# A change to a kernel

A Trainium2 kernel in raw Bass. Each change is traced through the code before it is run; then its result is given, and at the end why.

## The inputs

From the reference program:

~~~python
D_MODEL = 1024
BATCH = 1
SEQ = 512
DEPTH = 2
GRID_W = 64
CTX_LEN = 256
HEAD_DIM = 64
N_Q_HEADS = 8
N_KV_HEADS = 2
GQA_GROUP = N_Q_HEADS // N_KV_HEADS
ATTN_WIDTH = N_Q_HEADS * HEAD_DIM
KV_WIDTH = N_KV_HEADS * HEAD_DIM
CONV_GROUPS = 4
CONV_WIDTH = CONV_GROUPS * 64
CONV_K = 3
FOURIER_GROUPS = 4
FOURIER_GROUP_DIM = 64
FOURIER_WIDTH = FOURIER_GROUPS * FOURIER_GROUP_DIM
N_BRANCHES = 3
D_FF = 4 * D_MODEL
Q_BLOCK = 128
ROPE_THETA = 10000.0
ROPE_HALF = HEAD_DIM // 2
EPS = 1e-6
N_MOD = 6
OFF_B = 0
OFF_C = OFF_B + CONV_WIDTH
OFF_X = OFF_C + CONV_WIDTH
OFF_F = OFF_X + CONV_WIDTH
OFF_Q = OFF_F + FOURIER_WIDTH
OFF_K = OFF_Q + ATTN_WIDTH
OFF_V = OFF_K + KV_WIDTH
OFF_G = OFF_V + KV_WIDTH
IN_WIDTH = OFF_G + N_BRANCHES * D_MODEL
N_EVEN = (DEPTH + 1) // 2
N_ODD = DEPTH // 2
CONF_WIDTH = D_MODEL // 2
CONF_KERNEL = 31
LRU_WIDTH = D_MODEL // 2
LRU_HEADS = 8
LRU_HEAD_DIM = LRU_WIDTH // LRU_HEADS
LRU_CONV = 4
LRU_C = 8.0
AB_OUT = CONF_WIDTH + LRU_WIDTH
def setup_inputs(seed=0):
    out = dict(first_inputs(seed))
    for name, value in second_inputs(seed + 1).items():
        if name != "x":
            out[name + "_2"] = value
    return out
def setup_inputs(seed=0):
    import zlib
    import numpy as np
    out = dict(_drawn_inputs(seed))
    spreads = {}
    factors = {'ctx': 2.874,
     'g_q': 8.0,
     'g_k': 8.0,
     'conf_ln_b_2': 3.896,
     'lru_b_a_2': 22.341,
     'lru_b_x_2': 8.0}
    for name, (base, spread) in spreads.items():
        noise = np.random.default_rng([zlib.crc32(name.encode()), seed]).standard_normal(out[name].shape)
        drawn = base * np.exp(spread * noise) if base else spread * noise
        out[name] = __import__('jax').numpy.asarray(drawn.astype(out[name].dtype))
    for name, factor in factors.items():
        out[name] = (out[name] * factor).astype(out[name].dtype)
    return out
~~~

## The kernel

This version passes the check below. Parts that the changes do not touch are left out, as marked.

~~~python
import itertools
from contextlib import ExitStack
import numpy as np
import concourse.bass as bass
from concourse import mybir
F32 = mybir.dt.float32
F32R = mybir.dt.float32r
ALU = mybir.AluOpType
ACT = mybir.ActivationFunctionType
AX_X = mybir.AxisListType.X
P = 128
D = 1024
KB = D // P
SEQ = 512
CTX = 256
DEPTH = 2
HEAD = 64
N_HEADS = 8
N_MOD = 6
FF = 4096
FF2 = 2816
EPS = 1e-6
R = 4
TILE = KB * P
LEAD = 3
FFN_GROUPS = ((0, 8), (8, 8), (16, 6))
FFN_TILES = sum(2 * n + KB for _, n in FFN_GROUPS)
KT_ALL = (SEQ + CTX) // P
Z_B, Z_C, Z_X, Z_F, Z_Q, Z_K = 0, 2, 4, 6, 8, 12
FIRST = 2 * KB
FIRST_AGAIN = {14: 4, 15: 5}
HALF_GROUPS = {(0, "ctx"): (0, 8, 16), (0, "main"): (1, 0, 0), (1, "main"): (1, 0, 0)}
MOD_STEPS = tuple((i, k, s) for i in range(N_MOD) for k in range(KB) for s in range(2 if i < 2 else 1))
MOD_AT = tuple(u for u in range(60) for _ in range(2 if u % 16 == 4 else 1))
MOD_BUFFERS = 3
assert len(MOD_STEPS) == len(MOD_AT)
def mod_last(i, k):
    return max(n for n, (a, b, _) in enumerate(MOD_STEPS) if (a, b) == (i, k))
FRONT = (Z_F, Z_F + 1, Z_K, Z_Q, "dft", Z_Q + 1, "mix", Z_Q + 2, Z_Q + 3,
         Z_C, Z_X, Z_B, Z_C + 1, Z_X + 1, Z_B + 1, Z_K + 1)
HEAD_BLOCKS = (Z_K, Z_Q, Z_Q + 1, Z_Q + 2, Z_Q + 3)
M_ORDER = (6, 7, 0, 1, 2, 3, 4, 5)
CONF_WIDTH = 31
QK_ORDER = (0, 4, 1, 5, 2, 6, 3, 7)
WARM, WARM_MIXED, WARM_POST = (4, 2, 8), (0, 2, 11), (2, 2, 11)
TAP_STEPS = 6
DVE_TAPS = (0,) + tuple(range(4 * TAP_STEPS + 1, CONF_WIDTH))
# ... lines 48 to 53 stand in the diff
def tap_at(b, j, i):
    return divmod((4 * b + j) * TAP_STEPS + i, 32)
def mix_tiles(stream):
    return 2 if stream == "main" else 1
def fill_tiles(layer, stream):
    of, g0, n = HALF_GROUPS[layer, stream]
    out = []
    for i in range(16):
        out.append(("gate", i))
        for g in range(g0 + n * i // 16, g0 + n * (i + 1) // 16):
            out += [("mod", 2 * g), ("mod", 2 * g + 1)]
        if i % 4 == 3:
            out.append(("branch", i // 4))
    return out
def vector_columns():
    cols, at = {}, 0
    for name, n in (
        ("c", 8), ("c_ctx", 8), ("b_mod0", 48), ("b_mod1", 48),
        ("g1_0", 8), ("g1_1", 8), ("g2_0", 8), ("g2_1", 8),
        ("w_conv0", 6), ("w_conv1", 6), ("gq0", 1), ("gq1", 1), ("gk0", 1), ("gk1", 1),
        ("pre_mix0", 8), ("pre_mix1", 8), ("post_mix0", 8), ("post_mix1", 8),
        ("pre_ffn0", 8), ("pre_ffn1", 8), ("post_ffn0", 8), ("post_ffn1", 8),
        ("ab_b", 16), ("conf_w", 31 * 4), ("conf_b", 4), ("ln_g", 4), ("ln_b", 4),
        ("lru_w", 16), ("lru_b", 4), ("lru_ba", 4), ("lru_bx", 4), ("lru_lam", 4),
        ("ml_b", 16), ("ml_bg", 1), ("head_g", 8),
    ):
        cols[name] = (at, n)
        at += n
    return cols, at
VCOL, N_VCOL = vector_columns()
def plan():
    steps, at = [], 0
    def add(kind, n, layer=0, stream="main"):
        nonlocal at
        steps.append((kind, layer, stream, at))
        at += n
    def block(layer, stream):
        if (layer, stream) == (0, "main"):
            add("norm1", 0, layer, stream)
            add("roots", 0, 1, "ctx")
        add("front", 15 + mix_tiles(stream), layer, stream)
        add("attn", len(fill_tiles(layer, stream)), layer, stream)
        add("merge", 12, layer, stream)
        add("w_o", 8, layer, stream)
        if (layer, stream) == (0, "ctx"):
            add("x_roots", 0)
        add("norm2", 0, layer, stream)
        add("ff", 64, layer, stream)
    add("mod", FIRST)
    add("norm1", 0, 0, "ctx")
    block(0, "ctx")
    block(0, "main")
    add("kv_norm1", 2, 1, "main")
    block(1, "main")
    add("pre_mix", 0, 0)
    add("ab", AB_TILES)
    add("mix_out", 8, 0)
    add("post_mix", 0, 0)
    add("pre_ffn", 0, 0)
    add("ffn", FFN_TILES, 0)
    add("post_ffn", 0, 0)
    add("ml_in", 10)
    add("mlstm", 15)
    add("mix_out", 8, 1)
    add("post_mix", 0, 1)
    add("pre_ffn", 0, 1)
    add("ffn", FFN_TILES, 1)
    add("post_ffn", 0, 1)
    return steps, at
def stream_tiles(w):
# ... lines 124 to 177 left out
    for kind, layer, stream, at in plan()[0]:
# ... lines 179 to 183 left out
        elif kind == "front":
            for block in FRONT:
                if block == "dft":
                    dft()
                elif block == "mix":
                    mix(SEQ if stream == "main" else CTX)
                else:
                    cols(w["w_in"][layer], block * P, 1)
# ... lines 192 to 294 left out
    def now(self, sem, more=0):
        n = self.n.get(id(sem), 0) + more
        if self.i is not None and id(sem) in self.per:
# ... lines 298 to 300 left out
    def next(self, sem, n=1):
# ... lines 302 to 312 left out
def build(nc, ws, vecs, mats, ropes, x_in, ctx_in, bv_in, out, upto=None):
# ... lines 314 to 317 left out
    with ExitStack() as stack:
        def sb(name, shape, dt=F32):
            return stack.enter_context(nc.sbuf_tensor(name, shape, dt))
        def sem(name):
            return stack.enter_context(nc.semaphore(name))
# ... lines 323 to 358 left out
        ring = stack.enter_context(nc.psum_tensor("ring", [P, R, SEQ], F32))
# ... lines 360 to 446 left out
        s_x = sem("residual_ready")
        s_conv = sem("conv_ready")
        s_gate = sem("lru_gates_ready")
        s_gread = sem("lru_gates_read")
        s_rec = sem("recurrent_input_ready")
        s_rec_hi = sem("recurrent_input_upper")
        s_rec_lo = sem("recurrent_input_lower")
        s_ci = sem("conv_input_ready")
        s_columns = [sem(f"conv_columns_loaded{b}") for b in range(4)]
        s_pe_taps = sem("taps_of_tensor_engine_done")
        s_gx = sem("gated_input_ready")
        s_dec = sem("decays_ready")
        s_dec_sq = sem("decays_squared")
        s_one_less = sem("one_less_square_ready")
        s_drive = sem("drive_root_ready")
        s_lru = sem("lru_out_ready")
        s_lru_hi = sem("lru_out_upper")
        s_lru_lo = sem("lru_out_lower")
        s_mean = sem("ln_mean_ready")
        s_cent = sem("ln_centred")
        s_ln_sq = sem("ln_squares_ready")
        s_ln_sum = sem("ln_square_sums_ready")
        s_conv_sum = sem("conv_blocks_added")
        s_ln_sq_sum = sem("ln_squares_added")
        s_ln_root = sem("ln_root_ready")
        s_ln_rstd = sem("ln_rstd_ready")
        s_ln_spread = sem("ln_rstd_spread")
        s_ln = sem("ln_scaled")
        s_conf_hi = sem("conformer_upper")
        s_conf_lo = sem("conformer_lower")
        s_mix_sq = sem("mixed_squares_ready")
        s_mix_sum = sem("mixed_squares_added")
        s_h_sq = sem("residual_squares_ready")
        s_h_sum = sem("residual_squares_added")
        s_h_spread = sem("deferred_rstd_spread")
        s_h_rstd = sem("deferred_rstd_ready")
        s_scaled = sem("first_tiles_scaled")
        s_v_first = sem("first_values_ready")
        s_act = sem("activated")
        s_lam = sem("decay_ready")
        s_row = sem("gate_rows_ready")
        s_col = sem("gate_columns_ready")
        s_row_at = [sem(f"row_at_all_partitions{i}") for i in range(2)]
        s_gated = sem("numerator_gated")
        s_diag = sem("diagonal_ready")
        s_thr = sem("threshold_ready")
        s_normed = sem("head_normed")
        s_qk_hi = sem("qk_upper_ready")
        s_prod = sem("weights_ready")
        s_prod_hi = sem("weights_upper_ready")
        s_den = sem("denominator_ready")
        s_den_sq = sem("denominator_squared")
        s_total = sem("head_total_ready")
        s_acc = sem("squares_summed")
        s_first_hi = sem("first_normed_block_upper")
        s_rstd = sem("rstd_ready")
        s_rspread = sem("rstd_spread")
        s_first_in = [sem(f"first_mod_weights_loaded{t}") for t in range(FIRST)]
        s_first = sem("first_mod_weights_multiplied")
        s_first_rows = sem("first_mod_rows_copied")
        s_first_cols = sem("first_mod_columns_ready")
        s_xc_sq = sem("ctx_squares_ready")
        s_first_shift = sem("first_shift_ready")
        s_x_sq = sem("x_squares_ready")
        s_x_added = sem("x_squares_added")
        s_x_sum = sem("x_squares_summed")
        s_x_root = sem("x_roots_ready")
        s_mod_cols = sem("mod_columns_ready")
        s_mod_in = [sem(f"mod_weights_loaded{i}") for i in range(MOD_BUFFERS)]
        s_mod_read = sem("mod_weights_used")
        s_chunk_sum = sem("mod_products_summed")
# ... lines 518 to 523 stand in the diff
        def x_of(stream):
            return x if stream == "main" else xc
        def first_row(i):
            return ring[:, 2 * i, 0:2 * P]
        def first_rows(i):
            return scr[:, 3 - i, CTX:]
        def two_blocks(buf, b):
            return buf[:, b:b + 2, :].rearrange("p a b -> p (a b)")
        def first_tile(t):
            if t < R:
                return raw[:, t, :]
            if t in FIRST_AGAIN:
                return first_tile(FIRST_AGAIN[t])
            if t < 2 * R:
                return two_blocks(x, 2 * (t - R))
            return two_blocks(z, 2 * (t - 2 * R))
        def first_columns(i):
            return bank[2 + i][:, 0:2 * KB].rearrange("p (j q s) -> p q j s", j=2, s=2)
        bias_rows, bias_columns = scr[0:8, 1, 0:P], bank[2][:, 2 * KB:2 * KB + 8]
        xc_squares = z[:, 12:16, :].rearrange("p a b -> p (a b)")
        x_total = z[:, 0:2, CTX:]
        def x_square(k):
            return x_total if k == 0 else z[:, 2 + 2 * (k % 2):4 + 2 * (k % 2), CTX:]
        def summed(kind, layer, stream):
            return kind in ("roots", "norm2", "post_mix", "post_ffn") or (kind, layer) == ("pre_mix", 0)
        def first_roots(stream):
            return small[:, 56:60] if stream == "main" else small[:, 60:64]
        first_main = first_roots("main")
        CTX_BLOCKS = {**{56 + k: (k,) for k in range(6)}, 62: (6, 7)}
        CTX_LOWS = {**{57 + k: (k,) for k in range(5)}, 62: (5, 6), 63: (7,)}
        def ctx_normed(k):
            return z[:, k // 2 % 2, k % 2 * CTX:(k % 2 + 1) * CTX]
        def ctx_shift(k):
            return mod[:, 1, k:k + 1, 1:2].rearrange("p a b -> p (a b)")
        CTX_K, ctx_k_square = Z_B, z[:, Z_B + 1, :CTX]
        def summed_at(kind, layer, stream):
            return 0 if (kind, layer, stream) == ("roots", 0, "ctx") else 2
        root_cols, rstd_cols = small[:, 48:52], small[:, 52:56]
        def halves(ap):
            return ap.rearrange("p (g m) -> p g m", g=2)
        def by_parity(ap):
            return ap.rearrange("p (m g) -> p g m", g=2)
        def gate_out(i):
            m, branch = M_ORDER[i // 2], i % 2
            return scr[:, m % 2, :] if branch else z[:, m, :]
        def attn_gate(m):
            return z[:, 12 + m if m < 4 else 4 + m, :]
        class Fill:
            def __init__(self, layer, stream, first, shares):
                self.first, self.T, self.layer, self.of = first, length(stream), layer, HALF_GROUPS[layer, stream][0]
                self.tiles = fill_tiles(layer, stream)
                self.places = 2 if stream == "main" else 4
                self.job, self.reader, self.columns = [], [], {}
                n = {"act": 0, "dve": 0}
                def job(by):
                    n[by] += 1
                    self.reader.append((by, n[by]))
                due = None
                for t, (kind, i) in enumerate(self.tiles):
                    if kind != "mod" or i % 2 == 0:
                        self.job.append(len(self.reader))
                        for _ in range(4 if kind == "branch" else 1):
                            job("dve" if kind == "branch" else "act")
                    else:
                        self.job.append(self.job[-1])
                    if due is not None and (kind == "gate" or t == len(self.tiles) - 1):
                        self.columns[t] = (due, len(self.reader))
                        job("dve")
# ... lines 592 to 597 left out
                total = sum(cost[kind] for kind, _ in self.tiles)
                self.ends, at = [0], 0
                for t, (kind, _) in enumerate(self.tiles):
# ... lines 601 to 686 left out
                turns = 0
            for u in range(turns * size, n):
                body(first + u, u, 0)
        def at(ap, block, off):
            if isinstance(off, int):
                return ap[:, block, :]
            return ap[:, bass.ds(off + block, 1), :].rearrange("p o n -> p (o n)")
        @block.sync
        def _(sp):
            sp.dma_start(vec[:, :], vecs).then_inc(s_vec, 16)
            for t in range(FIRST):
                if t in FIRST_AGAIN:
                    sp.wait_ge(s_first, FIRST_AGAIN[t] + 1)
                if t == FIRST - 2:
                    sp.dma_start(raw[:, 0, :], ws[FIRST]).then_inc(loaded[0], 16)
                sp.dma_start(first_tile(t), ws[t]).then_inc(s_first_in[t], 16)
                if t == R - 1:
                    sp.dma_start(mat[:, :], mats).then_inc(s_mat, 16)
                if t == 2 * R - 1:
                    sp.dma_start(xc[:, :, :], ctx_in.rearrange("(k p) t -> p k t", p=P)).then_inc(s_ctx, 16)
                    sp.dma_start(bias_rows, bv_in.rearrange("o (h p) -> (o h) p", p=P)).then_inc(s_bv, 16)
            for u in range(1, R):
                sp.dma_start(raw[:, u, :], ws[FIRST + u]).then_inc(loaded[u], 16)
            sp.wait_ge(s_first, FIRST)
            sp.dma_start(x[:, :, :], x_in.rearrange("(k p) t -> p k t", p=P)).then_inc(s_in, 16)
            def load(t, at_index, after):
                sp.wait_ge(w_ready, after)
                sp.dma_start(raw[:, t % R, :], at_index).then_inc(loaded[t % R], 16)
            def loads(a, b):
                with sp.Fori(0, (b - a) // R, 1) as i:
                    for u in range(R):
                        sp.wait_ge(w_ready, i * R + (a + u - R + 1))
                        sp.dma_start(raw[:, u, :], ws[bass.ds(i * R + (a + u), 1)].rearrange("o p n -> (o p) n"))\
                            .then_inc(loaded[u], 16)
            def mod_load(tile):
                if tile >= MOD_BUFFERS:
                    sp.wait_ge(s_mod_read, mod_last(*divmod(tile - MOD_BUFFERS, KB)) + 1)
                sp.dma_start(mod_weights(tile), ws[n_tiles + tile]).then_inc(s_mod_in[tile % MOD_BUFFERS], 16)
            def shifted_columns(b):
                sp.wait_ge(s_ci, b + 1)
                for s in range(4):
                    for j in range(4):
                        sp.dma_start(conv_columns(b)[32 * s:32 * s + 32, j, 1 + s:], z[32 * j:32 * j + 32, b, 0:SEQ - 1 - s])\
                            .then_inc(s_columns[b], 16)
            mid = -(-ff_main // R) * R
            end = mid + 64
            loads(FIRST + R, mid)
            for t in range(mid, end):
                load(t, ws[t], t - R + 1)
                for tile in range(N_MOD * KB):
                    before = MOD_AT[mod_last(*divmod(tile - MOD_BUFFERS, KB))] if tile >= MOD_BUFFERS else -LEAD - R
                    if t == max(mid, ff_main + before + LEAD + R):
                        mod_load(tile)
            last = n_tiles // R * R
            ab0 = ab_first // R * R
            ab1 = -(-(ab_first + AB_TILES + R) // R) * R
            loads(end, ab0)
            for t in range(ab0, ab1):
                n = t - ab_first
                if n == AB_GAP:
                    sp.wait_ge(w_ready, t - R + 1)
                    sp.sem_inc(loaded[t % R], 16)
                else:
                    if AB_TAPS <= n - R < AB_TILES:
                        sp.wait_ge(tile_done, t + 1)
                    load(t, ws[t], t - R + 1)
                if n in AB_COLUMNS:
                    shifted_columns(AB_COLUMNS.index(n))
# ... lines 755 to 764 stand in the diff
            def split(c, off=0):
                t = c + LEAD
                if isinstance(off, int) and t >= n_tiles:
                    return
                if isinstance(off, int) and t in raw_tiles:
                    act.wait_ge(w_hi_ready, t)
                    act.sem_inc(w_hi_ready, 1)
                    return
                act.wait_ge(loaded[t % R], off * (16 // R) + 16 * ((t - FIRST) // R + 1))
                act.wait_ge(tile_done, off + (t + 1))
                nc.scalar.activation(w_hi[:, t % R, :], raw[:, t % R, :], ACT.Copy).then_inc(w_hi_ready, 1)
            def done(c, off=0):
                act.wait_ge(tile_done, off + (c + 1 + R))
            def begun(at_tile):
                act.wait_ge(post, at_tile + R)
            def squares(src, n, T, residual=False):
                for k in range(n):
                    if residual:
                        act.wait_ge(s_x, C.next(s_x))
                    if k >= 2:
                        act.wait_ge(ss_ready, C.next(ss_ready))
                    nc.scalar.activation(scr[:, k % 2, :T], src(k), ACT.Square).then_inc(sq_ready, 1)
                act.wait_ge(ss_ready, C.next(ss_ready, min(n, 2)))
            def root(ps, T, count):
                nc.scalar.activation(scr[:, 2, :T], ps[:, :T], ACT.Sqrt, bias=eps[:, 0:1], scale=1.0 / count)\
                    .then_inc(root_ready, 1)
            def upper(n, src, dst, bias=None, then=None, first=hi_ready):
                for k in range(n):
                    if k == 4 and then:
                        then()
                    act.wait_ge(t_ready, C.next(t_ready))
                    made = hi_ready if k else first
                    if bias is None:
                        nc.scalar.activation(dst(k), src(k), ACT.Copy).then_inc(made, 1)
                    else:
                        nc.scalar.activation(dst(k), src(k), ACT.Identity, bias=bias(k)).then_inc(made, 1)
            def column_roots(T, cols=root_cols):
                n = T // P
                nc.scalar.activation(cols[:, 0:n].rearrange("p (a b) -> p a b", b=1), banks[:, 0:n, 0:1], ACT.Sqrt,
                                     bias=eps[:, 0:1], scale=1.0 / D).then_inc(root_ready, 1)
            def root_table():
                nc.scalar.activation(unused_root[:, :], eps[:, 0:1], ACT.Sqrt)
            def gain_norm(first, is_summed):
                begun(first)
                if is_summed:
                    act.wait_ge(ss_ready, C.next(ss_ready))
                else:
                    squares(lambda k: x[:, k, :], KB, SEQ, residual=True)
                column_roots(SEQ)
                upper(KB, lambda k: scr[:, k % 4, :], lambda k: h_hi[:, k, :], first=s_first_hi)
            def post_norm(first, mixed):
                if not mixed:
                    root_table()
                act.wait_ge(ss_ready, C.next(ss_ready))
                column_roots(SEQ)
                if mixed:
                    split(first)
            def biased(c, off, o, func, column):
                nc.scalar.activation(o, ring[:, c % R, :], func, bias=column).then_inc(evac, 1)
            def col(name, i, off):
                at0 = VCOL[name][0] + i
                return vec[:, at0:at0 + 1] if isinstance(off, int) else vec[:, bass.ds(off + at0, 1)]
            def ab(first):
                def tile(n, o, func, bias, scale=1.0):
                    c = first + n
                    split(c)
                    done(c)
                    nc.scalar.activation(o, ring[:, c % R, :], func, bias=bias, scale=scale).then_inc(post, 1)
# ... lines 833 to 891 left out
                decays()
                value(9, 2)
                powers()
                gate(10, 2)
                power_squares()
                value(11, 3)
                gate(12, 3)
                act.wait_ge(s_one_less, 4)
                tile(13, z[:, 12, :], ACT.Gelu_apprx_tanh, v("ab_b", 8))
                for b in range(1, 4):
                    tile(AB_GELU + b, z[:, 12 + b, :], ACT.Gelu_apprx_tanh, v("ab_b", 8 + b))
                tap_tile(17)
                drive_roots()
                tap_tile(18)
                lru_upper(0)
                lru_upper(1)
                lru_upper(2)
                tap_tile(19)
                lru_upper(3)
                tap_tile(20)
                for b in range(4):
                    act.wait_ge(s_cent, b + 1)
                    nc.scalar.activation(scr[:, b, :], z[:, 4 + b, :], ACT.Square).then_inc(s_ln_sq, 1)
                split(first + AB_TILES)
                act.wait_ge(s_ln_sum, 1)
                nc.scalar.activation(root_cols, bank[1][:, 0:4], ACT.Sqrt, bias=eps[:, 0:1], scale=1.0 / (4 * P))\
                    .then_inc(s_ln_root, 1)
                nc.scalar.activation(unused_root[:, :], eps[:, 0:1], ACT.Silu)
                for b in range(4):
                    act.wait_ge(s_ln, b + 1)
                    nc.scalar.activation(y_hi[:, b, :], z[:, 4 + b, :], ACT.Silu, bias=v("ln_b", b)).then_inc(act_own, 1)
                    C.next(act_own)
                    nc.scalar.activation(z[:, 4 + b, :], z[:, 4 + b, :], ACT.Silu, bias=v("ln_b", b)).then_inc(s_conf_hi, 1)
            def mix_out(layer, first):
                for u in range(KB):
                    c = first + u
                    if layer or u:
                        split(c)
                    if u == KB - 1:
                        root_table()
                    done(c)
                    if 3 <= u < KB - 1:
                        act.wait_ge(s_mix_sum, 6 * layer + u - 2)
                    nc.scalar.activation(square_at(u, 0, KB - 1), ring[:, c % R, :], ACT.Square).then_inc(s_mix_sq, 1)
                    nc.scalar.activation(z[:, u, :], ring[:, c % R, :], ACT.Copy).then_inc(evac, 1)
            def residual_square(i, k):
                if k >= 3:
                    act.wait_ge(s_h_sum, 7 * i + k - 2)
                nc.scalar.activation(square_at(k, 0), x[:, k, :], ACT.Square).then_inc(s_h_sq, 1)
            def residual_parts(i, first, gain):
                begun(first)
                for k in range(KB):
                    act.wait_ge(s_x, C.next(s_x))
                    nc.scalar.activation(h_hi[:, k, :], x[:, k, :], ACT.Copy, scale=v(gain, k))\
                        .then_inc(hi_ready if k else s_first_hi, 1)
                    if k < 3:
                        residual_square(i, k)
                residual_square(i, 3)
                residual_square(i, 4)
                for u in range(4):
                    c = first + u
                    split(c + 1)
                    done(c)
                    nc.scalar.activation(first_raw(u), ring[:, c % R, :], ACT.Copy).then_inc(post, 1)
                    if u < 3:
                        residual_square(i, 5 + u)
                act.wait_ge(ss_ready, C.next(ss_ready))
                column_roots(SEQ)
# ... lines 960 to 965 stand in the diff
                split(first + 6)
                for m in range(2):
                    act.wait_ge(s_scaled, scaled_before[i] + m + 1)
                    nc.scalar.activation(scr[:, m, :], scr[:, m, :], ACT.Silu).then_inc(evac, 1)
                for u in range(4, FFN_TILES):
                    c = first + u
                    pos, n = (u % 24, 8) if u < 48 else (u - 48, 6)
                    if u > 6:
                        split(c)
                    if pos >= 2 * n or pos % 2:
                        continue
                    act.wait_ge(post, c + 1 + R)
                    g = scr[:, pos // 2 % 2, :]
                    nc.scalar.activation(g, g, ACT.Silu).then_inc(evac, 1)
            def query_key_parts(h, first=0, last=4):
                b, lo0 = 4 * (h % 2), h % 2 * HEAD
                s, other = slice(lo0, lo0 + HEAD), slice(HEAD - lo0, P - lo0)
                q, k = z[s, h // 2, :], z[s, 4 + h // 2, :]
                parts = ((kv[s, b, :], q, 1.0), (kv[other, b, :], q, 1.0),
                         (kv[s, b + 2, :], k, HEAD ** -0.5), (kv[0:HEAD, b + 3, :], k, HEAD ** -0.5))
                for o, src, scale in parts[first:last]:
                    nc.scalar.activation(o, src, ACT.Copy, scale=scale).then_inc(s_qk_hi, 1)
            def exponentials(h, n):
                act.wait_ge(s_diag, C.next(s_diag))
                j = n * P
                a_col, e = small[:, n * 8 + h:n * 8 + h + 1], scr[:, n % 2, :]
                nc.scalar.activation(e[:, j:j + P], e[:, j:j + P], ACT.Exp, bias=a_col).then_inc(s_exp, 1)
                if n < 3:
                    nc.scalar.activation(e[:, j + P:], row_of(h)[:, j + P:], ACT.Exp, bias=a_col)\
                        .then_inc(s_exp, 1)
            def row_sent(h):
                if h == 7:
                    act.wait_ge(s_gated, 1)
                act.dma_start(row_of(h), row[0][h:h + 1, :].unsqueeze(1).to_broadcast([1, P, SEQ])).then_inc(s_row_at[h % 2], 16)
            def threshold_sent(h):
                if h:
                    act.wait_ge(s_den, h)
                act.dma_start(thr_row, row[1][h:h + 1, :]).then_inc(s_thr, 16)
            def ml_in(first):
                i = deferred("ml_in", 1)
                split(first)
                residual_parts(i, first, "pre_mix1")
                act.wait_ge(s_h_spread, i + 1)
                nc.scalar.activation(h_rstd, bank[0][:, :], ACT.Copy).then_inc(s_h_rstd, 1)
                split(first + 5)
                f_rows = slice(32, 40)
                rows = [scr[f_rows, n, :] for n in range(2)]
                def biased(u):
                    if u < 4:
                        act.wait_ge(s_scaled, scaled_before[i] + u + 1)
                    else:
                        act.wait_ge(post, first + u + 1 + R)
                    o = projected(u)
                    column = v("ml_bg") if u == 0 else v("ml_b", QK_ORDER[u - 1]) if u < 9 else v_bias[:, 0:1]
                    nc.scalar.activation(o, o, ACT.Identity, bias=column).then_inc(s_v_first if u == 9 else act_own, 1)
                    if u < 9:
                        C.next(act_own)
                def parts(k):
                    upper(1, lambda _: renormed(k), lambda _: y_hi[:, k, :])
                biased(0)
                biased(1)
                act.wait_ge(act_own, C.now(act_own) - 1)
                step(nc.scalar.activation(rows[1], rows[0], ACT.Abs))
                step(nc.scalar.activation(rows[1], rows[1], ACT.Exp, scale=-1.0))
                nc.scalar.activation(rows[1], rows[1], ACT.Ln, bias=mat[f_rows, 0:1]).then_inc(s_act, 1)
                biased(2)
                act.wait_ge(act_own, C.now(act_own))
                query_key_parts(0)
# ... lines 1034 to 1211 left out
            def front(layer, stream, first):
                T, nf = length(stream), mix_tiles(stream)
                def z_tile(c, block):
                    split(c)
                    done(c)
                    nc.scalar.activation(z[:, block, :T], ring[:, c % R, :T], ACT.Copy).then_inc(evac, 1)
# ... lines 1218 to 1357 left out
            def ff(layer, stream, first):
# ... lines 1359 to 1369 left out
                for u in range(64):
# ... lines 1371 to 1377 left out
                    for k in CTX_BLOCKS.get(u, ()):
                        if k == 0:
                            done(first + 55)
                        upper(1, lambda _: ctx_normed(k), lambda _: h_hi[:, k, :CTX], lambda _: ctx_shift(k))
# ... lines 1382 to 1445 left out
        @block.tensor
        def _(pe):
# ... lines 1448 to 1489 left out
            def keep_warm(first, n):
                pe.wait_ge(post, first + 2)
                for _ in range(n):
# ... lines 1493 to 1982 left out
            def four_abreast(first):
                k0 = C.now(lo_ready)
                C.next(lo_ready, KB)
                def block(u, k):
# ... lines 1987 to 1996 left out
                for k in range(1, KB - 2):
                    pe.wait_ge(lo_ready, k0 + k + 1)
                    for u in range(4):
                        block(u, k)
                pe.wait_ge(lo_ready, k0 + KB)
                for u in range(4):
                    block(u, KB - 2)
                    block(u, KB - 1)
# ... lines 2005 to 2216 left out
        @block.vector
        def _(dve):
# ... lines 2219 to 2283 left out
            def normed_parts(T, src, gain_of, shift_of=None, kept=None, shift_made=None):
# ... lines 2285 to 2288 left out
                for k in range(KB + lag):
                    if k < KB:
# ... lines 2291 to 2294 left out
                        nc.vector.scalar_tensor_tensor(scr[:, k % 4, :T], src[:, k, :T], gain_of(k), rstd[:, :T],
# ... lines 2296 to 2344 left out
            def gains(layer, half, conditions=2):
                sc, g = (3 * half + 1) * KB, VCOL[f"g{half + 1}_{layer}"][0]
# ... lines 2347 to 2365 left out
            def head_normed(n, T, main, block=None):
                b = z[:, HEAD_BLOCKS[n] if block is None else block, :T]
# ... lines 2368 to 2374 left out
            def key_parts(stream, block=Z_K):
# ... lines 2376 to 2378 left out
                step(nc.vector.tensor_copy(y_hi[:, 0, :T], z[:, block, :T]))
                step(nc.vector.tensor_tensor(y_lo[:, 0, :T], z[:, block, :T], f(y_hi[:, 0, :T]), ALU.subtract))
# ... lines 2381 to 2626 left out
                    step(nc.vector.tensor_tensor(o.rearrange("p (q j) s -> p q j s", j=2), turned_sums(i)[:, :, :, 0:n],
                                                 bias.rearrange("p (q j o) -> p q j o", j=2, o=1)
                                                 .to_broadcast([P, 4, 2, n]), ALU.add))
                if i in (1, 4):
                    gains(1, i // 3, n)
            def ff(layer, stream, first):
                T = length(stream)
                def mod_step(u):
                    for n in range(len(MOD_STEPS)):
                        if MOD_AT[n] == u:
                            i, k, s = MOD_STEPS[n]
                            tile = i * KB + k
                            if s == 0:
                                dve.wait_ge(s_mod_in[tile % MOD_BUFFERS], 16 * (tile // MOD_BUFFERS + 1))
                            o, c_col = mod_products(i, s), c_act[:, s * KB + k:s * KB + k + 1]
                            if k == 0:
                                ins = nc.vector.tensor_scalar(o, mod_weights(tile), c_col, None, ALU.mult)
                            else:
                                dve.wait_ge(s_mod_read, n - 1 if i < 2 else n)
                                ins = nc.vector.scalar_tensor_tensor(o, mod_weights(tile), c_col, o, ALU.mult, ALU.add)
                            ins.then_inc(s_mod_read, 1)
                    for i in range(N_MOD):
                        if i < LATE_SUMS and u - 2 in [a for a in range(64) if i in summed_after(a)]:
                            mod_added(i)
                    if u == 50:
                        dve.wait_ge(root_ready, C.now(root_ready))
                        nc.vector.reciprocal(rstd_cols[:, :CTX // P], first_roots("ctx")[:, :CTX // P]).then_inc(s_rstd, 1)
                        C.next(s_rstd)
                    if u == 56:
                        dve.wait_ge(s_rspread, C.next(s_rspread))
                    blocks, lows = CTX_BLOCKS.get(u, ()), CTX_LOWS.get(u, ())
                    for n in range(2):
                        for k in blocks[n:n + 1]:
                            ctx_block(k)
                        for k in lows[n:n + 1]:
                            ctx_low(k)
                def ctx_block(k):
                    if k >= 4:
                        dve.wait_ge(lo_ready, C.now(lo_ready))
                    issue(nc.vector.scalar_tensor_tensor(ctx_normed(k), xc[:, k, :], gain[:, 1, 0, 1, k:k + 1],
                                                         bank[0][:, :CTX], ALU.mult, ALU.mult), t_ready)
                def ctx_low(k):
                    dve.wait_ge(hi_ready, C.next(hi_ready))
                    issue(nc.vector.scalar_tensor_tensor(h_lo[:, k, :CTX], ctx_normed(k), ctx_shift(k), f(h_hi[:, k, :CTX]),
                                                         ALU.add, ALU.subtract), lo_ready)
                def body(c, u, off, between=None):
                    m = u % 16
                    lower_w(c, off)
                    if between:
                        between()
                    if m < KB:
                        dve.wait_ge(evac, C.next(evac))
                        step(nc.vector.tensor_tensor(z[:, m % 2, :T], scr[:, m % 2, :T], scr[:, m % 2, :T], ALU.mult))
                        step(nc.vector.tensor_copy(y_hi[:, m, :T], z[:, m % 2, :T]))
                        step(nc.vector.tensor_tensor(y_lo[:, m, :T], z[:, m % 2, :T], f(y_hi[:, m, :T]),
                                                ALU.subtract), post)
                    else:
                        if m == 2 * KB - 1:
                            squares_done()
                        o = residual(c, m - KB, off, 0, layer, stream, 5)
                        if m == 2 * KB - 1:
                            last_squares(o, T)
                        else:
                            add_squares(o, T, start=m == KB)
                if (layer, stream) == (0, "main"):
                    for u in range(64):
                        body(first + u, u, 0, lambda: mod_step(u))
                else:
# ... lines 2695 to 2706 stand in the diff
                dve.wait_ge(s_x, C.now(s_x))
            def mix_out(layer, first):
                for u in range(KB):
                    if layer or u:
                        lower_w(first + u)
                    dve.wait_ge(evac, C.next(evac))
                    posted()
                    if 1 <= u < KB - 1:
                        dve.wait_ge(s_mix_sq, KB * layer + u + 1)
                        if u > 1:
                            dve.wait_ge(s_mix_sum, 6 * layer + u - 1)
                        nc.vector.tensor_tensor(scr[:, 2, :], scr[:, 2, :], square_at(u, 0), ALU.add).then_inc(s_mix_sum, 1)
            def passed(n, first):
                def body(c, u, off):
                    lower_w(c, off)
                    dve.wait_ge(evac, C.next(evac))
                    posted()
                grouped(dve, n, first, body, C, {evac: R, post: R})
            def ab(first):
                def lower_tile(n):
                    lower_w(first + n)
                def recurrent(b):
                    dve.wait_ge(post, first + b + 1 + R)
                    o = xv[:, b, :]
                    for back in range(4):
                        w_col = v("lru_w", 4 * (3 - back) + b)
                        if back == 0:
                            ins = nc.vector.tensor_scalar(o, z[:, 8 + b, :], w_col, v("lru_b", b), ALU.mult, ALU.add)
                        else:
                            ins = nc.vector.scalar_tensor_tensor(o[:, back:], z[:, 8 + b, 0:SEQ - back], w_col,
                                                                 o[:, back:], ALU.mult, ALU.add)
                        if back < 3:
                            step(ins)
                        else:
                            ins.then_inc(s_rec, 1)
                def recurrent_lower(b):
                    dve.wait_ge(s_rec_hi, b + 1)
                    nc.vector.tensor_tensor(y_lo[:, 4 + b, :], xv[:, b, :], f(y_hi[:, 4 + b, :]), ALU.subtract)\
                        .then_inc(s_rec_lo, 1)
                def conv_input(b):
                    dve.wait_ge(post, first + AB_GATE_TILE[b] + 1 + R)
                    nc.vector.scalar_tensor_tensor(z[:, b, :], z[:, 4 + b, :], 1.0, z[:, b, :], ALU.add, ALU.mult)\
                        .then_inc(s_ci, 1)
                written = {}
                def taps(b, start, stop):
                    o = z[:, 4 + b, :]
                    for n in range(start, stop):
                        back = DVE_TAPS[n]
                        w_col = v("conf_w", 4 * (CONF_WIDTH - 1 - back) + b)
                        if n == 0:
                            dve.wait_ge(s_ci, b + 1)
                            ins = nc.vector.tensor_scalar(o, z[:, b, :], w_col, v("conf_b", b), ALU.mult, ALU.add)
                        else:
                            dve.wait_ge(dve_own, written[b])
                            ins = nc.vector.scalar_tensor_tensor(o[:, back:], z[:, b, 0:SEQ - back], w_col, o[:, back:],
                                                                 ALU.mult, ALU.add)
                        written[b] = issue(ins)
                def gated_inputs():
                    for b in range(4):
                        dve.wait_ge(s_gread, 2 * b + 2)
                        nc.vector.scalar_tensor_tensor(xv[:, b, :], scr[:, b, :], 1.0, xv[:, b, :], ALU.add, ALU.mult)\
                            .then_inc(s_gx, 1)
                def one_less_squares():
                    for b in range(4):
                        dve.wait_ge(s_dec_sq, b + 1)
                        nc.vector.scalar_tensor_tensor(scr[:, b, :], scr[:, b, :], 1.0, z[:, 12 + b, :], ALU.add, ALU.mult)\
                            .then_inc(s_one_less, 1)
                def drive(b):
# ... lines 2775 to 2896 left out
            def residual_parts(i, first, mixed, gain):
# ... lines 2898 to 2903 left out
                for k in range(KB + 1):
# ... lines 2905 to 2913 left out
                    if k < KB:
                        dve.wait_ge(dve_own, scaled)
                        nc.vector.tensor_tensor(x[:, k, :], x[:, k, :], z[:, k, :], ALU.add).then_inc(s_x, 1)
                        C.next(s_x)
# ... lines 2918 to 3247 left out
~~~

## The check

Each version is built for the chip and then run in the instruction-level simulator with its race detector on. The run must end, and the outputs must be finite and agree with the reference within bounds. A version can fail by a data race, a semaphore race, a deadlock, NaN or inf, wrong values, a read of memory that it has not written, or a refusal by the build. The simulator fills memory that was never written with NaN and refuses most reads of bytes that still belong to an earlier tile.

## Change 1, to the kernel above

~~~diff
--- before.py
+++ after.py
@@ -48,6 +48,7 @@
 PAD = 16
 FF_SQUARES = 7
 LATE_SUMS = 4
+ADDED_IN_DRAM = 5
 AB_GATE_TILE = (5, 7, 10, 12)
 AB_LRU, AB_GELU, AB_GAP, AB_TAPS, AB_TILES = 8, 13, 17, 18, 21
 AB_COLUMNS = (12, 14, 17, 19)
@@ -518,6 +519,8 @@
         s_strip_sum = sem("mod_products_summed_on_strips")
         s_strip_rows = sem("mod_strip_rows_copied")
         s_out = sem("stored")
+        s_residual_out = sem("residual_stored")
+        s_last_scaled = sem("last_blocks_scaled")
         block = stack.enter_context(nc.Block())
         def length(stream):
             return SEQ if stream == "main" else CTX
@@ -755,10 +758,16 @@
             loads(ab1, last)
             for t in range(last, n_tiles):
                 load(t, ws[t], t - R + 1)
-            for k in range(KB):
-                sp.wait_ge(s_x, 3 * KB + k + 1)
+            for k in range(ADDED_IN_DRAM, KB):
+                sp.wait_ge(s_x, 3 * KB + k - ADDED_IN_DRAM + 1)
                 sp.dma_start(out[k * P:(k + 1) * P, :], x[:, k, :]).then_inc(s_out, 16)
             sp.wait_ge(s_out, 16 * KB)
+        @block.gpsimd
+        def _(pool):
+            pool.wait_ge(s_residual_out, 16)
+            for k in range(ADDED_IN_DRAM):
+                pool.wait_ge(s_last_scaled, k + 1)
+                pool.dma_start(out[k * P:(k + 1) * P, :], z[:, k, :], accum_op=ALU.add).then_inc(s_out, 16)
         @block.scalar
         def _(act):
             C = Counts()
@@ -960,6 +969,10 @@
             def ffn(layer, first):
                 i = deferred("ffn", layer)
                 residual_parts(i, first, f"pre_ffn{layer}")
+                if layer:
+                    n = ADDED_IN_DRAM
+                    act.dma_start(out[0:n * P, :].rearrange("(k p) t -> p k t", p=P), x[:, 0:n, :])\
+                        .then_inc(s_residual_out, 16)
                 split(first + 5)
                 act.wait_ge(s_h_spread, i + 1)
                 nc.scalar.activation(h_rstd, bank[0][:, :], ACT.Copy).then_inc(s_h_rstd, 1)
@@ -2695,12 +2708,15 @@
                     grouped(dve, 64, first, body, C, {evac: KB, dve_own: 4 * KB - 3, post: 2 * KB}, size=16)
             def post_norm(gain_of):
                 column_rstd(SEQ)
-                for k in range(KB + 1):
+                for k in range(ADDED_IN_DRAM):
+                    nc.vector.scalar_tensor_tensor(z[:, k, :], z[:, k, :], gain_of(k), ring[:, 0, :],
+                                                   ALU.mult, ALU.mult).then_inc(s_last_scaled, 1)
+                for k in range(ADDED_IN_DRAM, KB + 1):
                     if k < KB:
                         nc.vector.scalar_tensor_tensor(z[:, k, :], z[:, k, :], gain_of(k), ring[:, 0, :],
                                                        ALU.mult, ALU.mult).then_inc(dve_own, 1)
                         C.next(dve_own)
-                    if k:
+                    if k > ADDED_IN_DRAM:
                         dve.wait_ge(dve_own, C.now(dve_own) - (1 if k < KB else 0))
                         nc.vector.tensor_tensor(x[:, k - 1, :], x[:, k - 1, :], z[:, k - 1, :], ALU.add).then_inc(s_x, 1)
                         C.next(s_x)
~~~

### Trace

1. Hunks in order.
   - (a) New constant `ADDED_IN_DRAM = 5`.
   - (b) Two new semaphores, `s_residual_out` and `s_last_scaled`.
   - (c) SP's final stores now cover k = 5..7, waiting `3 * KB + k - 5 + 1`. The last wait `s_out >= 16 * KB` stays.
   - (d) A new `@block.gpsimd` stream waits `s_residual_out >= 16`. For k = 0..4 it then waits `s_last_scaled >= k + 1` and accumulates `z[:, k, :]` into `out` rows k*128..k*128+127.
   - (e) Activation's `ffn(1)` issues one DMA, `x[:, 0:5, :]` to `out[0:640, :]`, right after `residual_parts`.
   - (f) Vector's `post_norm` scales z blocks 0..4 with an increment of `s_last_scaled` and no addition. Blocks 5..7 keep scale and add.

2. Who calls the changed `post_norm`? If it served several residual additions, dropping the additions for k < 5 would corrupt x. The plan has four: post_mix 0, post_ffn 0, post_mix 1 and post_ffn 1. Vector's `residual_parts(i, first, mixed, gain)` contains its own `x[:, k, :] + z[:, k, :]` with `s_x`. Activation calls `residual_parts` for ffn 0, ml_in and ffn 1, each consuming eight `s_x`. That accounts for three additions and 24 increments. The old SP wait `3 * KB + k + 1` agrees: the fourth set is the final one. The dispatch lines are left out, but these counts leave one use for `post_norm`, the last.

3. `s_x` values. Before the final `post_norm` the count is 24. The new loop runs k = 5, 6, 7, 8.
   - k = 5 scales z5 only, since `k > ADDED_IN_DRAM` is false.
   - k = 6 scales z6, then adds x5, giving 25.
   - k = 7 scales z7, then adds x6, giving 26.
   - k = 8 adds x7, giving 27.

   SP waits 25, 26 and 27 for blocks 5, 6 and 7. These match.

4. `dve_own` in that loop. At k = 6, z5 and z6 have been counted, and `C.now(dve_own) - 1` demands z5's increment. At k = 7 it demands z6's. At k = 8 nothing is subtracted and z7 is demanded. The five new instructions do not touch `dve_own`, and `C.next` is not called for them, so count and semaphore agree. They are the same in-place operation on distinct z blocks that stood there before. They read `ring[:, 0, :]` after `column_rstd(SEQ)`, and none reads what another wrote.

5. Can Activation's DMA read x before its additions land? In `residual_parts`, `for k in range(KB)` carries `act.wait_ge(s_x, C.next(s_x))`. On the third call the waits reach 17..24. The DMA follows in the same stream, after all eight waits. Vector attached `s_x` to the adding instruction itself, and the Trainium skill (PSUM page) states that engine-attached updates fire on completion. The bytes of x0..x4 are final residuals by then.

6. Can something overwrite x0..x4 while that DMA reads? The next printed writes of x are in `post_norm`, now limited to blocks 5, 6 and 7. Each block is a separate 512-column run, so the DMA's range 0:5 and these writes are disjoint. Vector's ffn body is left out. The old final addition needed `x[:, k, :]` intact through the ffn for every k, so no stage between can use those blocks as scratch. `x[:, 0:5, :]` is therefore stable.

7. Shapes of that DMA. `out[0:640, :]` rearranged with p = 128 gives [128, 5, 512], and x gives [128, 5, 512]. Row k*128+p maps to partition p, block k, the same map as `ctx_in` and `x_in` and as the old stores. The SBUF side has partition in dim 0 and the inner run is contiguous. Activation already issues DMAs in `row_sent`. There is no cast: x is stored to `out` by SP without one.

8. Is the accumulate ordered after the plain store? Both touch rows 0..639 of `out`. The Trainium skill's DMA page warns that an accumulating DMA reads and later writes its destination, so the earlier DMA's full semaphore must be awaited. `pool.wait_ge(s_residual_out, 16)` is that full count. The semaphore has one DMA only, so no partial counts from another transfer can fill it. The five accumulates hit disjoint rows k*128..k*128+127, and SP's stores hit rows 640..1023. No two unordered accesses overlap in `out`.

9. Is z ready for each accumulate? Vector's `.then_inc(s_last_scaled, 1)` is attached to the scaling. Vector completes in order, so value k+1 means blocks 0..k are scaled. Nothing printed writes z after `post_norm`. The later iterations touch z5..z7 only, so there is no overwrite while Pool's DMA reads.

10. Legality of the accumulate. The DMA page ties accumulation during a DMA to SWDGE, that is GpSimd, and this DMA is issued there. Source is SBUF, destination is HBM, neither is PSUM. Shapes are [128, 512] on both sides. The destination names each element once. The dtype of z is in a left-out declaration. z is used with fp32 arithmetic and split into upper and lower parts, as an fp32 buffer would be.

11. Does `s_out` now race? Pool's five DMAs add 80 and SP's three add 48, total 128 = `16 * KB`. The only wait is for the full 128, which no subset can meet. Increments from two queues commute, and there is no intermediate wait. The DMA page's hazard of shared semaphores concerns waits below the total.

12. Deadlock? Pool waits on Activation's DMA, which depends on `s_x` up to 24 and on the other waits of `residual_parts` ahead of it, and on Vector's scaling. Neither waits for Pool. SP waits for both at the end. Pool's `s_last_scaled` waits run 1..5, and exactly five increments exist. The chain is acyclic.

13. Values. Before, out = x + z*gain*rstd. Now x is stored, then the same scaled z is added in the DMA. Both orders add one fp32 pair, so the result stays within bounds. Any early-exit handling of `upto` is left out.

14. Space and resources. Two more semaphores are added against the 256 on the core, of which some are reserved. The printed list is long, but its full total cannot be formed. No SBUF or PSUM tensor is added. Whether another `@block.gpsimd` exists in left-out lines is not visible; the printed streams are sync, scalar, tensor and vector. The SWDGE descriptor scratch is a reserved carveout by the SBUF page, outside the tensors.

15. Forecast. The riskiest new access is the read-modify-write of `out` rows 0..639 behind Activation's store. `pool.wait_ge(s_residual_out, 16)` closes it, with `pool.wait_ge(s_last_scaled, k + 1)` closing the source side. The changed counts 25..27 and 128 come out exact. What remains is unseen: the semaphore total, the dtype of z and a possible second Pool block. The version is expected to pass.

Verdict before the run: it passes the check (chance of passing: 86 in 100).

### Result

The version failed with a semaphore race.

~~~text
SemaphoreRace: SP (I-574) increments semaphore 245:stored from 80 to 96 and is not ordered after Pool (I-25199)'s wait for it >= 80, which can be met by Pool (I-584) (incremented it to 16), Pool (I-586) (incremented it to 32), Pool (I-588) (incremented it to 48), Pool (I-590) (incremented it to 64), Pool (I-592) (incremented it to 80) and also by Pool (I-586) (incremented it to 32), Pool (I-588) (incremented it to 48), Pool (I-590) (incremented it to 64), Pool (I-592) (incremented it to 80) and this update: on hardware the wait may pass after either.
~~~

## Trying a fix

The message names a Pool wait, I-25199, for `stored` >= 80. No printed line of the Pool stream waits on `s_out`, so it is likely the wait for Pool's own DMAs that the build adds at the end: five accumulates of 16 make 80. Change 1 made Pool's five accumulates increment the same `s_out` as SP's three stores. SP's I-574 is not ordered after that wait or after Pool's fifth increment, so 80 can be four Pool increments and one of SP's, with one accumulate still unfinished. Step 11 counted only `sp.wait_ge(s_out, 16 * KB)`. The line at fault is Pool's `.then_inc(s_out, 16)`. A repair has to keep SP's increments out of Pool's count. A semaphore of Pool's own does so without delaying the stores; SP then waits for 48 and 80 separately.

~~~diff
--- before.py
+++ after.py
@@ -522,4 +522,5 @@
         s_residual_out = sem("residual_stored")
         s_last_scaled = sem("last_blocks_scaled")
+        s_added_out = sem("added_in_dram")
         block = stack.enter_context(nc.Block())
         def length(stream):
@@ -762,5 +763,6 @@
                 sp.wait_ge(s_x, 3 * KB + k - ADDED_IN_DRAM + 1)
                 sp.dma_start(out[k * P:(k + 1) * P, :], x[:, k, :]).then_inc(s_out, 16)
-            sp.wait_ge(s_out, 16 * KB)
+            sp.wait_ge(s_out, 16 * (KB - ADDED_IN_DRAM))
+            sp.wait_ge(s_added_out, 16 * ADDED_IN_DRAM)
         @block.gpsimd
         def _(pool):
@@ -768,5 +770,5 @@
             for k in range(ADDED_IN_DRAM):
                 pool.wait_ge(s_last_scaled, k + 1)
-                pool.dma_start(out[k * P:(k + 1) * P, :], z[:, k, :], accum_op=ALU.add).then_inc(s_out, 16)
+                pool.dma_start(out[k * P:(k + 1) * P, :], z[:, k, :], accum_op=ALU.add).then_inc(s_added_out, 16)
         @block.scalar
         def _(act):
~~~

Only Pool's five accumulates now raise `s_added_out`, so a wait for 80 needs all five, and SP's three stores alone bring `s_out` to 48. Both final SP waits can be met, and data ordering is unchanged. The new risk is one more semaphore: `stored` already has number 245, three names now follow it, and left-out or built-in ones may exhaust the limit. A value fault hidden by the early stop is the other, smaller risk. Chance of passing: 86 in 100.

The patched version passed the check.

The run confirms that separate counts remove the semaphore race; the patched version was not run on a chip. The patch cures the fault: `s_out` counts SP's three stores, `s_added_out` Pool's five accumulates. It adds no order between them and gives up one more semaphore and no part of the change. Moving SP's three increments to the new semaphore instead should separate the counts as well, but that was not run. That the build adds I-25199 stays an inference.

## Why change 1 failed

The rule is that a wait for a count proves one group of DMAs complete only if increments outside that group are ordered after the wait, or after the increments it counts. The race message rests on this, and the Trainium skill's DMA page gives the same arithmetic for DMAs in flight that share a semaphore. Before the change SP alone stored to `out` and incremented `s_out`.

On a chip the Pool wait could pass early. SP's printed wait for 128 still needs all eight DMAs, and nothing printed on Pool follows its loop. Whether harm results depends on what I-25199 guards, which is not printed; not run.

The trace in hindsight. Step 11 went wrong: "The only wait is for the full 128, which no subset can meet." It counted only the printed waits and then set aside the DMA page's warning because it "concerns waits below the total". The wait that failed is exactly such a wait, so the step's "there is no intermediate wait" is false too.

That wait itself could not be read from the printed code. The sharing could: the change gave `s_out` a second issuing engine, and no printed wait orders SP's stores behind Pool's accumulates. The page's advice of one semaphore per in-flight slot should have kept the suspicion open.

Step 12 is incomplete for the same reason, since it gives Pool only its two printed kinds of wait. Step 15 calls 128 exact and leaves the shared semaphore off its list of open risks. The message does not contradict the data ordering in steps 5 to 9, and the patched version passed with that ordering unchanged.

To carry over. When a change makes a second engine issue DMAs that increment an existing completion semaphore, check whether either engine's own share can be met by a mix of both, and do not rely on the printed wait for the grand total being the only wait.
